# A change to a kernel

A Trainium2 kernel in raw Bass. Each change is traced through the code before it is run; then its result is given, and at the end why.

## The inputs

From the reference program:

~~~python
D_MODEL = 1024
BATCH = 1
SEQ = 256
DEPTH = 2
MEM_LEN = 256
ATTN_HEADS = 8
ATTN_WIDTH = D_MODEL // 2
ATTN_HEAD_DIM = ATTN_WIDTH // ATTN_HEADS
POOL_GROUPS = 4
POOL_WIDTH = D_MODEL // 4
POOL_GROUP_DIM = POOL_WIDTH // POOL_GROUPS
POOL_WINDOWS = (2, 4, 8, 16)
CONV_GROUPS = 4
CONV_WIDTH = D_MODEL // 4
CONV_K = 3
MIX_WIDTH = ATTN_WIDTH + POOL_WIDTH + CONV_WIDTH
IN_SPLIT_WIDTHS = (ATTN_WIDTH, ATTN_WIDTH, ATTN_WIDTH, POOL_WIDTH, CONV_WIDTH, CONV_WIDTH, CONV_WIDTH)
IN_PROJ_WIDTH = sum(IN_SPLIT_WIDTHS)
DILATED_BRANCHES = ((128, 1), (512, 4), (2048, 16))
MAX_WINDOW = 2048
Q_BLOCK = 128
NEG_INF = -1e30
REL_BUCKETS = 32
REL_MAX_DIST = 128
XATTN_HEADS = 4
XATTN_HEAD_DIM = 128
XATTN_WIDTH = XATTN_HEADS * XATTN_HEAD_DIM
D_FF_DENSE = 2816
N_EXPERTS = 8
TOP_K = 2
D_FF_EXPERT = 3584
N_DENSE = (DEPTH + 1) // 2
N_MOE = DEPTH // 2
EPS = 1e-6
kernel_name = "hybrid_dilated_pool_conv_moe_trunk"
_drawn_inputs = setup_inputs
def setup_inputs(seed: int = 0) -> dict:
    key = jax.random.key(seed)
    ks = jax.random.split(key, 24)
    f32 = jnp.float32
    def w(k, shape, fan_in):
        return jax.random.normal(k, shape, f32) * (fan_in ** -0.5)
    def gain(k, shape):
        return 1.0 + 0.02 * jax.random.normal(k, shape, f32)
    return {
        "x": jax.random.normal(ks[0], (BATCH, SEQ, D_MODEL), f32),
        "mem": jax.random.normal(ks[1], (BATCH, MEM_LEN, D_MODEL), f32),
        "rel_bias": 0.5 * jax.random.normal(ks[2], (REL_BUCKETS, ATTN_HEADS), f32),
        "mem_norm_g": gain(ks[3], (D_MODEL,)),
        "mix_norm_g": gain(ks[4], (DEPTH, D_MODEL)),
        "w_in": w(ks[5], (DEPTH, D_MODEL, IN_PROJ_WIDTH), D_MODEL),
        "conv_w": w(ks[6], (DEPTH, CONV_K, CONV_WIDTH), CONV_K),
        "pool_w": w(ks[7], (DEPTH, POOL_GROUPS, POOL_GROUP_DIM, POOL_GROUP_DIM), POOL_GROUP_DIM),
        "pool_scale": gain(ks[8], (DEPTH, POOL_WIDTH)) + 0.1 * jax.random.normal(ks[9], (DEPTH, POOL_WIDTH), f32),
        "w_out": w(ks[10], (DEPTH, MIX_WIDTH, D_MODEL), MIX_WIDTH),
        "xattn_norm_g": gain(ks[11], (DEPTH, D_MODEL)),
        "wq_x": w(ks[12], (DEPTH, D_MODEL, XATTN_WIDTH), D_MODEL),
        "wkv_x": w(ks[13], (DEPTH, D_MODEL, 2 * XATTN_WIDTH), D_MODEL),
        "wo_x": w(ks[14], (DEPTH, XATTN_WIDTH, D_MODEL), XATTN_WIDTH),
        "ffn_norm_g": gain(ks[15], (DEPTH, D_MODEL)),
        "w13_dense": w(ks[16], (N_DENSE, D_MODEL, 2 * D_FF_DENSE), D_MODEL),
        "w2_dense": w(ks[17], (N_DENSE, D_FF_DENSE, D_MODEL), D_FF_DENSE),
        "router_w": w(ks[18], (N_MOE, D_MODEL, N_EXPERTS), D_MODEL),
        "w13_moe": w(ks[19], (N_MOE, N_EXPERTS, D_MODEL, 2 * D_FF_EXPERT), D_MODEL),
        "w2_moe": w(ks[20], (N_MOE, N_EXPERTS, D_FF_EXPERT, D_MODEL), D_FF_EXPERT),
        "final_norm_g": gain(ks[21], (D_MODEL,)),
    }
def setup_inputs(seed=0):
    import zlib
    import numpy as np
    out = dict(_drawn_inputs(seed))
    spreads = {}
    factors = {'mem_norm_g': 4.799, 'xattn_norm_g': 8.0, 'final_norm_g': 7.555, 'ffn_norm_g': 3.043}
    for name, (base, spread) in spreads.items():
        noise = np.random.default_rng([zlib.crc32(name.encode()), seed]).standard_normal(out[name].shape)
        drawn = base * np.exp(spread * noise) if base else spread * noise
        out[name] = __import__('jax').numpy.asarray(drawn.astype(out[name].dtype))
    for name, factor in factors.items():
        out[name] = (out[name] * factor).astype(out[name].dtype)
    return out
~~~

## The kernel

This version passes the check below. Parts that the changes do not touch are left out, as marked.

~~~python
from contextlib import ExitStack
import numpy as np
import concourse.bass as bass
from concourse import mybir
F32, F32R, I32, BF16 = mybir.dt.float32, mybir.dt.float32r, mybir.dt.int32, mybir.dt.bfloat16
ACT = mybir.ActivationFunctionType
ALU = mybir.AluOpType
AX = mybir.AxisListType
P = 128
D = 1024
KD = D // P
T = 256
NT = T // P
DEPTH = 2
# ... lines 15 to 25 left out
FE = 3584
NE = 8
OVER = 3
ITEMS = NE + OVER
FT = 512
UNIT = 2048
RAW = 6
SPLIT = 3
LAYER_UNITS = 24
DENSE_UNITS = 36
ITEM_UNITS = 6 * (FE // FT)
DENSE_STEPS = FD // FT
ITEM_STEPS = FE // FT
MOE_BASE = DEPTH * LAYER_UNITS + DENSE_UNITS
# ... lines 40 to 67 left out
class Chain:
    def __init__(self, eng, sem):
        self.eng, self.sem, self.base, self.n = eng, sem, 0, 0
# ... lines 71 to 74 left out
    def wait(self):
        self.eng.wait_ge(self.sem, self.base + self.n)
    def link(self, ins):
        self.step(ins)
        self.wait()
    def restart(self, base):
# ... lines 81 to 89 stand in the diff
    with ExitStack() as ctx:
        _build(nc, io, ctx)
def _build(nc, io, ctx):
    def sb(name, shape, dt=F32):
        return ctx.enter_context(nc.sbuf_tensor(name, shape, dt))
    sems = {}
    def sem(name):
        if name not in sems:
# ... lines 98 to 105 stand in the diff
    xT_lo = sb("xT_lo", [P, KD, T], F32R)
    memT_hi = sb("memT_hi", [P, KD, T], F32R)
    memT_lo = sb("memT_lo", [P, KD, T], F32R)
    yT_hi = sb("yT_hi", [P, KD, T], F32R)
    yT_lo = sb("yT_lo", [P, KD, T], F32R)
    g_row = sb("g_row", [P, D])
    bias = sb("bias", [P, HEADS, T])
    qk = sb("qk", [P, 2, PAIRS, T])
# ... lines 114 to 150 left out
    first = sb("first", [P, OVER + 1])
# ... lines 152 to 154 left out
    S = prob[:, 0, 0:NT * P].rearrange("p (t r) -> p t r", t=NT)
    Sg = prob[:, 1, 0:NT * P].rearrange("p (t r) -> p t r", t=NT)
    SgT = probT[:, 0, 0:NT * P].rearrange("p (t r) -> p t r", t=NT)
    bank = [ctx.enter_context(nc.psum_tensor(f"bank{i}", [P, 512], F32)) for i in range(8)]
    skew = nc.dram_tensor("skew", [HEADS, P, SKEW_W], F32, kind="Internal")
    ident = mats[:, 0, :]
    before = mats[:, 1, :]
# ... lines 162 to 171 left out
    y_sb = qk_flat[:, 1024:2048]
    xgT_hi = yT_hi[:, 4:8, :].rearrange("p k t -> p (k t)").rearrange("p (k r) -> p k r", k=KD)
    xgT_lo = yT_lo[:, 4:8, :].rearrange("p k t -> p (k t)").rearrange("p (k r) -> p k r", k=KD)
    bias_flat = bias[:, :, :].rearrange("p h c -> p (h c)")
    def skew_stage(h):
        if h < 5:
            return bias_flat[:, h * SKEW_W:(h + 1) * SKEW_W]
# ... lines 179 to 187 stand in the diff
    @block.sync
    def _(sp):
        def load(st, u, src, width=UNIT):
            hold(sp, "raw_free", st.upto(u))
            dst = raw[:, u % RAW, 0:width]
            n = src.shape[-1]
            sp.dma_start(dst.rearrange("p (k c) -> p k c", c=n), src).then_inc(sem(f"raw{u % RAW}"), 16)
        def rows(w, k0, kn, c0, cn):
            return w.rearrange("(k p) c -> p k c", p=P)[:, k0:k0 + kn, c0:c0 + cn] if isinstance(c0, int) \
                else w.rearrange("(k p) c -> p k c", p=P)[:, k0:k0 + kn, bass.ds(c0, cn)]
        def up_units(st, u, w, width, col):
            for m in range(2):
                load(st, u + m, rows(w, 4 * m, 4, col, width), 4 * width)
        def down_units(st, u, w, j, half=False):
# ... lines 202 to 249 left out
        n_items = sp.value_load(info[0:1, 0:1], min_val=NE, max_val=ITEMS)
# ... lines 251 to 260 left out
    def _(pool):
# ... lines 262 to 285 left out
        with pool.Fori(0, DEPTH) as l:
            load_gain(l * 3 + 1, gain(io["mix_norm_g"], l))
            hold(pool, "x_ready", l * 3 + 1)
# ... lines 289 to 296 left out
        load_gain(3 * DEPTH + 1, gain(io["final_norm_g"]))
    @block.scalar
# ... lines 299 to 307 stand in the diff
            act.wait_ge(sem("square_act"), m + 1)
            act.wait_ge(sem("square_dve"), m + 1)
            act.activation(lnv[:, :], ss[:, :], ACT.Ln, scale=1.0 / D, bias=eps_col[:, 0:1])\
# ... lines 311 to 313 left out
            for i in range(4 if banks else 0):
                t, half = i // 2, i % 2
                act.wait_ge(sem("xT_mm"), m * 4 + i + 1)
                act.activation(dst[:, 4 * half:4 * half + 4, t * P:(t + 1) * P], banks4(banks[i]), ACT.Copy)\
                    .then_inc(sem("xT_hi"), 1)
        def silu_tiles(width, tiles, g_bank):
            for t in range(tiles):
                act.activation(hid[:, t, 0:width], bank[g_bank + t][:, 0:width], ACT.Silu)\
                    .then_inc(sem("silu"), 1)
        def hidT_hi(width, tiles, g_bank):
            for t in range(tiles):
                n = width // P
                act.activation(yT_hi[:, 0:n, t * P:(t + 1) * P], banks4(g_bank + t)[:, 0:n, :], ACT.Copy)\
                    .then_inc(sem("hidT_hi"), 1)
        act.wait_ge(sem("consts"), 1)
# ... lines 329 to 340 stand in the diff
                hi(st, u)
            used(act, st, 1)
            for b in range(2):
                act.activation(qk[:, 0, 2 * b:2 * b + 2, :], bank[4 + b][:, :].rearrange("p (c t) -> p c t", c=2),
                               ACT.Copy, scale=DH ** -0.5).then_inc(sem("q_sb"), 1)
            for u in range(4, 8):
                hi(st, u)
            used(act, st, 5)
            for t in range(NT):
                act.activation(v[:, t, :], bank[t][:, :], ACT.Copy).then_inc(sem("v_sb"), 1)
            hi(st, 8)
# ... lines 352 to 359 left out
            for b in range(2):
                act.activation(yT_hi[:, 4 + b, :], bank[2][:, b * T:(b + 1) * T], ACT.Copy, scale=pool_s[:, b:b + 1])\
                    .then_inc(sem("yT_hi"), 1)
            act.wait_ge(sem("conv_y"), l1)
            act.activation(yT_hi[:, 6:8, :], conv_y, ACT.Copy).then_inc(sem("yT_hi"), 1)
            for h in range(HEADS):
                act.wait_ge(sem("logits"), l * HEADS + h + 1)
                for t, (a, b) in enumerate(((0, P), (P, 3 * P))):
                    act.activation(prob[:, h % 2, a:b], prob[:, h % 2, a:b], ACT.Exp, bias=nmx[:, h % 2, t:t + 1],
                                   accum_out=den[:, t, h:h + 1]).then_inc(sem("exp"), 1)
            for t in range(NT):
                act.wait_ge(sem("yTok_mm"), l * 2 + t + 1)
# ... lines 372 to 377 stand in the diff
            used(act, st, 15)
            for b in range(2):
                act.activation(qk[:, 1, 2 * b:2 * b + 2, :], bank[4 + b][:, :].rearrange("p (c t) -> p c t", c=2),
                               ACT.Copy).then_inc(sem("xk_sb"), 1)
            hi(st, 18)
            hi(st, 19)
            used(act, st, 17)
            for t in range(NT):
                act.activation(v[:, t, :], bank[6 + t][:, :], ACT.Copy).then_inc(sem("xv_sb"), 1)
            used(act, st, 19)
            for b in range(2):
                act.activation(qk[:, 0, 2 * b:2 * b + 2, :], bank[4 + b][:, :].rearrange("p (c t) -> p c t", c=2),
                               ACT.Copy).then_inc(sem("xq_sb"), 1)
            for h in range(XHEADS):
# ... lines 392 to 394 left out
                for t in range(NT):
                    act.activation(prob[:, h % 2, t * T:(t + 1) * T], bank[6 + h % 2][:, t * T:(t + 1) * T], ACT.Exp,
                                   scale=XSCALE, bias=nmx[:, h % 2, t:t + 1],
                                   accum_out=den[:, t, h:h + 1]).then_inc(sem("xexp"), 1)
            for t in range(NT):
                act.wait_ge(sem("xyT_mm"), l * 2 + t + 1)
# ... lines 401 to 410 stand in the diff
                silu_tiles(FT, NT, 2)
                with act.Fori(1, DENSE_STEPS) as j:
                    sj = Stream(LAYER_UNITS + (j - 1) * 6, LAYER_UNITS // RAW + (j - 1))
                    hi(sj, 4)
                    hi(sj, 5)
                    act.wait_ge(sem("hidT_mm"), j)
                    hidT_hi(FT, NT, 2)
                    for u in range(6, 10):
                        hi(sj, u)
                    used(act, sj, 7)
# ... lines 421 to 429 left out
                hi(st, e + 5)
                used(act, st, e + 3)
                silu_tiles(FT // 2, NT, 2)
                hi(st, e + 6, 1024)
                act.wait_ge(sem("hidT_mm"), DENSE_STEPS + 1)
                hidT_hi(FT // 2, NT, 2)
                hi(st, e + 7, 1024)
            act.nop()
        act.wait_ge(sem("router_in"), 32)
        act.activation(router_hi[:, :, :], router[:, :, :], ACT.Copy).then_inc(sem("router_hi"), 1)
        act.wait_ge(sem("top_diff"), 1)
# ... lines 441 to 458 stand in the diff
                    sj = Stream(i * ITEM_UNITS + (j - 1) * 6 + MOE_BASE,
                                i * (ITEM_UNITS // RAW) + (j - 1) + MOE_BASE // RAW)
                    hi(sj, 4)
                    hi(sj, 5)
                    act.wait_ge(sem("hidT_mm"), i * ITEM_STEPS + j + MO)
                    hidT_hi(FT, 1, 2)
                    for u in range(6, 10):
                        hi(sj, u)
                    used(act, sj, 7)
                    silu_tiles(FT, 1, 2)
                e = 4 + 6 * (ITEM_STEPS - 1)
                hi(st, e)
                hi(st, e + 1)
# ... lines 472 to 490 stand in the diff
            dve.tensor_tensor_reduce(xn[:, 0, :], src[:, 0, :], src[:, 0, :], 1.0, 0.0, ALU.mult, ALU.add,
                                     ss[:, 0:1]).then_inc(sem("square_dve"), 1)
            dve.wait_ge(sem("square_dve"), m + 1)
            dve.wait_ge(sem("rstd_guess"), m + 1)
            c.step(dve.tensor_scalar(nw[:, 0, :], ss[:, :], 1.0 / D, EPS, ALU.mult, ALU.add))
            c.link(dve.tensor_tensor(nw[:, 1, :], r0[:, :], r0[:, :], ALU.mult))
            c.link(dve.tensor_tensor(nw[:, 2, :], nw[:, 0, :], nw[:, 1, :], ALU.mult))
            c.link(dve.tensor_scalar(nw[:, 1, :], nw[:, 2, :], -0.5, 1.5, ALU.mult, ALU.add))
# ... lines 499 to 503 left out
            for i in range(4 if banks else 0):
                t, half = i // 2, i % 2
# ... lines 506 to 515 stand in the diff
        def gate_tiles(width, tiles, silus):
            for t in range(tiles):
                dve.wait_ge(sem("silu"), silus + (t + 1))
                dve.tensor_tensor(hid[:, t, 0:width], hid[:, t, 0:width], bank[t][:, 0:width], ALU.mult)\
                    .then_inc(sem("hid_ready"), 1)
        def hidT_lo(width, tiles, g_bank, his):
            n = width // P
            for t in range(tiles):
# ... lines 524 to 530 stand in the diff
        c.step(dve.memset(pool_a[:, :, :], 0.0))
        c.step(dve.memset(pool_b[:, :, :], 0.0))
# ... lines 533 to 537 left out
        norm(0, mem_sb, (0, 1, 2, 3), memT_hi, memT_lo)
        dve.wait_ge(sem("x_in"), 16)
        dve.sem_inc(sem("x_ready"), 1)
        head = c.n
        with dve.Fori(0, DEPTH) as l:
# ... lines 543 to 569 left out
            dve.tensor_tensor(pooled, pooled, u_pool, ALU.subtract).then_inc(sem("pooled"), 1)
# ... lines 571 to 585 left out
            for b in range(2):
                dve.wait_ge(sem("yT_hi"), l * 5 + 2)
                dve.scalar_tensor_tensor(yT_lo[:, 4 + b, :], bank[2][:, b * T:(b + 1) * T], pool_s[:, b:b + 1],
                                         yT_hi[:, 4 + b, :].bitcast(F32), ALU.mult, ALU.subtract)\
                    .then_inc(sem("yT_lo"), 1)
            dve.wait_ge(sem("yT_hi"), l * 5 + 3)
            dve.wait_ge(sem("conv_y"), l1)
            rest(yT_lo[:, 6:8, :], conv_y, yT_hi[:, 6:8, :]).then_inc(sem("yT_lo"), 1)
# ... lines 594 to 621 left out
            for t in range(NT):
                dve.wait_ge(sem("yT_hi"), l * 5 + 4 + t)
                s = (slice(None), slice(0, 4), slice(t * P, (t + 1) * P))
# ... lines 625 to 631 stand in the diff
                lo(st, u)
            for i in range(XHEADS + 1):
# ... lines 634 to 656 left out
            for t in range(NT):
                dve.wait_ge(sem("xyT_hi"), l * 2 + t + 1)
                s = (slice(None), slice(0, 4), slice(t * P, (t + 1) * P))
# ... lines 660 to 666 stand in the diff
                st = Stream(LAYER_UNITS, LAYER_UNITS // RAW)
                for u in range(4):
                    lo(st, u)
                gate_tiles(FT, NT, 0)
                with dve.Fori(1, DENSE_STEPS) as j:
                    sj = Stream(LAYER_UNITS + (j - 1) * 6, LAYER_UNITS // RAW + (j - 1))
                    lo(sj, 4)
                    lo(sj, 5)
                    hidT_lo(FT, NT, 2, (j - 1) * NT)
                    for u in range(6, 10):
                        lo(sj, u)
                    gate_tiles(FT, NT, j * NT)
                e = 4 + 6 * (DENSE_STEPS - 1)
                lo(st, e, 1024)
                lo(st, e + 1, 1024)
                hidT_lo(FT, NT, 2, (DENSE_STEPS - 1) * NT)
                lo(st, e + 2, 1024)
                lo(st, e + 3, 1024)
                lo(st, e + 4)
                lo(st, e + 5)
                gate_tiles(FT // 2, NT, DENSE_STEPS * NT)
# ... lines 688 to 694 stand in the diff
        dve.wait_ge(sem("router_in"), 32)
        dve.wait_ge(sem("router_hi"), 1)
# ... lines 697 to 710 left out
        dve.tensor_tensor(top[:, 1, :], top[:, 4, :], top[:, 0, :], ALU.subtract).then_inc(sem("top_diff"), 1)
        dve.tensor_tensor(mask[:, :, :], sel1[:, :, :], sel2[:, :, :], ALU.add).then_inc(sem("mask"), 1)
# ... lines 713 to 742 left out
        dve.tensor_copy(info[0:1, :], first[0:1, :]).then_inc(sem("info_ready"), 1)
        dve.wait_ge(sem("info_ready"), 1)
        n_items = dve.value_load(info[0:1, 0:1], min_val=NE, max_val=ITEMS)
        def select(out, places_of, with_gate):
            for t in range(NT):
                if with_gate:
                    last = dve.tensor_scalar(out[:, t, :], iota, places_of[:, 0, t:t + 1], places_of[:, 1, t:t + 1],
                                             ALU.is_equal, ALU.mult)
                else:
                    last = dve.tensor_scalar(out[:, t, :], iota, places_of[:, 0, t:t + 1], None, ALU.is_equal)
            return last
        def gathered_lo(i):
            for b in range(2):
# ... lines 756 to 761 stand in the diff
        routed = head + DEPTH * DVE_LAYER + c.n
        MO = DENSE_STEPS + 1
        MT = NT * MO
        ITEM_CHAIN = 1
        with dve.Fori(0, ITEMS) as i:
# ... lines 767 to 774 stand in the diff
                dve.wait_ge(sem("gather_mm"), i * 2 + 2)
                select(S, now[:, 1, :, :], False).then_inc(sem("select"), 1)
                with dve.Fori(1, ITEM_STEPS) as j:
                    sj = Stream(i * ITEM_UNITS + (j - 1) * 6 + MOE_BASE,
                                i * (ITEM_UNITS // RAW) + (j - 1) + MOE_BASE // RAW)
                    lo(sj, 4)
                    lo(sj, 5)
                    hidT_lo(FT, 1, 2, i * ITEM_STEPS + (j - 1) + MT)
                    for u in range(6, 10):
                        lo(sj, u)
                    gate_tiles(FT, 1, i * ITEM_STEPS + j + MT)
                e = 4 + 6 * (ITEM_STEPS - 1)
                lo(st, e)
                lo(st, e + 1)
                hidT_lo(FT, 1, 2, i * ITEM_STEPS + (ITEM_STEPS - 1) + MT)
                dve.wait_ge(sem("select_mm"), i + 1)
# ... lines 791 to 806 stand in the diff
    @block.tensor
    def _(pe):
        def passes(out, hi_l, lo_l, hi_r, lo_r, start, stop):
# ... lines 810 to 839 stand in the diff
                for half in range(2):
                    for k in range(4):
# ... lines 842 to 848 stand in the diff
        for h in range(HEADS):
            pe.matmul(bank[h][:, 0:SKEW_W], rel[:, h:h + 1].broadcast_to([BUCKETS + 1, P]), table[:, :],
# ... lines 851 to 853 left out
        with pe.Fori(0, DEPTH) as l:
            l1 = l + 1
            st = Stream(l * (LAYER_UNITS + DENSE_UNITS), l * ((LAYER_UNITS + DENSE_UNITS) // RAW))
            xs = (xT_hi, xT_lo)
            pe.wait_ge(sem("xT_lo"), l * 12 + 4)
            norm(l * 3 + 1, (0, 1, 2, 3))
            pe.wait_ge(sem("xT_lo"), l * 12 + 8)
            features_out(st, 0, 0, xs, (4, 5), True, False)
# ... lines 862 to 869 stand in the diff
            features_out(st, 8, 0, xs, (4, 5), True, False)
            features_out(st, 9, 4, xs, (4, 5), False, True)
            hold(pe, "params_in", l * 48 + 64)
            hold(pe, "pooled", l1)
            for b in range(2):
                for g in range(2):
                    r = slice(g * 64, g * 64 + 64)
                    mm = pe.matmul(bank[2][r, b * T:(b + 1) * T], pool_w[r, b, :], pooled[r, b, :],
                                   start=True, stop=True)
            mm.then_inc(sem("pool_mm"), 1)
# ... lines 880 to 882 left out
            for i in range(HEADS + 2):
# ... lines 884 to 892 left out
                if 1 <= i <= HEADS:
# ... lines 894 to 897 left out
                    for b in range(3):
                        mm = pe.transpose(bank[h % 2][:, b * P:(b + 1) * P], prob[:, h % 2, b * P:(b + 1) * P], ident)
                    mm.then_inc(sem("probT_mm"), 1)
                if i >= 2:
                    h = i - 2
                    pe.wait_ge(sem("probT_sb"), l * HEADS + h + 1)
                    d = slice(h * DH, (h + 1) * DH)
# ... lines 905 to 909 left out
            for t in range(NT):
                pe.wait_ge(sem("y_tok"), l * 2 + t + 1)
                for k in range(4):
# ... lines 913 to 929 stand in the diff
            features_out(st, 19, 4, xs, (4, 5), False, True)
            pe.wait_ge(sem("xv_sb"), l1 * 2)
            pe.wait_ge(sem("xq_sb"), l1 * 2)
            for i in range(XHEADS + 2):
                if i < XHEADS:
# ... lines 935 to 937 left out
                    for t in range(NT):
                        mm = pe.matmul(bank[6 + h % 2][:, t * T:(t + 1) * T], qk[:, 0, h, t * P:(t + 1) * P],
                                       qk[:, 1, h, :], start=True, stop=True)
                    mm.then_inc(sem("xlogits_mm"), 1)
                if 1 <= i <= XHEADS:
# ... lines 943 to 946 left out
                    for b in range(4):
                        mm = pe.transpose(bank[h % 2][:, b * P:(b + 1) * P], prob[:, h % 2, b * P:(b + 1) * P], ident)
                    mm.then_inc(sem("xprobT_mm"), 1)
                if i >= 2:
# ... lines 951 to 953 left out
                    for t in range(NT):
                        for b in range(2):
                            a = (2 * t + b) * P
                            mm = pe.matmul(bank[2 + t][:, d], probT[:, h % 2, a:a + P], v[:, b, d],
                                           start=(b == 0), stop=(b == 1))
                    mm.then_inc(sem("xpv_mm"), 1)
            for t in range(NT):
                pe.wait_ge(sem("xy_tok"), l * 2 + t + 1)
                for k in range(4):
                    mm = pe.transpose(bank[4 + t][:, k * P:(k + 1) * P], y_tok[:, t, k * P:(k + 1) * P], ident)
# ... lines 964 to 970 stand in the diff
            def up(st, u, ks, width, xs, banks):
# ... lines 972 to 996 stand in the diff
            with pe.If(l < 1):
                st = Stream(LAYER_UNITS, LAYER_UNITS // RAW)
                clear((4, 5, 6, 7))
                up(st, 0, None, FT, xs, (0, 1))
                up(st, 2, None, FT, xs, (2, 3))
                with pe.Fori(1, DENSE_STEPS) as j:
                    sj = Stream(LAYER_UNITS + (j - 1) * 6, LAYER_UNITS // RAW + (j - 1))
                    pe.wait_ge(sem("hid_ready"), j * NT)
                    up(sj, 4, lambda: turn(FT, NT), FT, xs, (0, 1))
                    pe.wait_ge(sem("hidT_lo"), j * NT)
                    up(sj, 6, None, FT, xs, (2, 3))
                    down(sj, 8, NT)
                e = 4 + 6 * (DENSE_STEPS - 1)
                pe.wait_ge(sem("hid_ready"), DENSE_STEPS * NT)
                up(st, e, lambda: turn(FT, NT), FT // 2, xs, (0, 1))
                pe.wait_ge(sem("hidT_lo"), DENSE_STEPS * NT)
                up(st, e + 2, None, FT // 2, xs, (2, 3))
                down(st, e + 4, NT)
# ... lines 1015 to 1021 stand in the diff
            out, r = bank[0][:, t * NE:(t + 1) * NE], slice(t * P, (t + 1) * P)
            for k in range(KD):
                passes(out, xT_hi[:, k, r], xT_lo[:, k, r], router_hi[:, k, :], router_lo[:, k, :],
                       k == 0, False)
                mm = pe.matmul(out, xT_lo[:, k, r], router_lo[:, k, :], start=False, stop=(k == KD - 1),
                               skip_group_check=True)
        mm.then_inc(sem("router_mm"), 1)
# ... lines 1029 to 1035 left out
        n_items = pe.value_load(info[0:1, 0:1], min_val=NE, max_val=ITEMS)
        def gather(i):
            pe.wait_ge(sem("select"), i + 1)
            for b in range(2):
                for k in range(4):
                    a = (4 * b + k) * P
                    for t in range(NT):
# ... lines 1043 to 1048 stand in the diff
        gs = (xgT_hi, xgT_lo)
        with pe.Fori(0, ITEMS) as i:
# ... lines 1051 to 1058 stand in the diff
                                i * (ITEM_UNITS // RAW) + (j - 1) + MOE_BASE // RAW)
                    pe.wait_ge(sem("hid_ready"), i * ITEM_STEPS + j + MT)
                    up(sj, 4, lambda: turn(FT, 1), FT, gs, (0,))
                    pe.wait_ge(sem("hidT_lo"), i * ITEM_STEPS + j + MT)
                    up(sj, 6, None, FT, gs, (2,))
                    down(sj, 8, 1)
# ... lines 1065 to 1067 left out
                for t in range(NT):
                    mm = pe.transpose(bank[1][:, t * P:(t + 1) * P], Sg[:, t, :], ident)
                mm.then_inc(sem("select_mm"), 1)
# ... lines 1071 to 1085 stand in the diff
def kernel(**inputs):
    import concourse.bacc as bacc
# ... lines 1088 to 1099 left out
~~~

## The check

Each version is built for the chip and then run in the instruction-level simulator with its race detector on. The run must end, and the outputs must be finite and agree with the reference within bounds. A version can fail by a data race, a semaphore race, a deadlock, NaN or inf, wrong values, a read of memory that it has not written, or a refusal by the build. The simulator fills memory that was never written with NaN and refuses most reads of bytes that still belong to an earlier tile. The race detector takes semaphore waits and drains, with what follows from them, as order. Queue order serves between TensorE's matmuls and transposes, except in the row-tile case below; on another engine it does not order a compute instruction's write after an earlier compute instruction's read, whatever the distance. It also counts as data races, when nothing orders them, two engines on one PSUM bank and 32-partition quadrant, reads included; two matmuls from different row tiles of one tiling mode into one bank and quadrant; and two Pool instructions in which different Q7 cores both read or both write the same 16 partitions, the cores being counted from each operand's start partition. A wait on an engine's compute instruction covers its earlier compute instructions. Most reads of SBUF or PSUM bytes last written under another tensor's name are refused, padding included.

## Change 1, to the kernel above

~~~diff
--- before.py
+++ after.py
@@ -81,9 +81,9 @@
         self.base, self.n = base, 0
 class Stream:
     def __init__(self, first, rounds):
-        self.first, self.rounds = first, rounds
-    def upto(self, u):
-        return self.first + (u + 1)
+        self.halves, self.rounds = first * 2, rounds
+    def upto(self, u, half=1):
+        return self.halves + (2 * u + half + 1)
     def landed(self, u):
         return (self.rounds + (u // RAW + 1)) * 16
 def build(nc, io):
@@ -98,8 +98,8 @@
             sems[name] = ctx.enter_context(nc.semaphore(name))
         return sems[name]
     raw = sb("raw", [P, RAW, UNIT])
-    w_hi = sb("w_hi", [P, SPLIT, UNIT], F32R)
-    w_lo = sb("w_lo", [P, SPLIT, UNIT], F32R)
+    w_hi = sb("w_hi", [P, SPLIT, 2, UNIT // 2], F32R)
+    w_lo = sb("w_lo", [P, SPLIT, 2, UNIT // 2], F32R)
     x = sb("x", [P, NT, D])
     xn = sb("xn", [P, NT, D])
     xT_hi = sb("xT_hi", [P, KD, T], F32R)
@@ -179,9 +179,10 @@
         return (prob[:, h - 5, 0:SKEW_W] if h < 7 else probT[:, 0, 0:SKEW_W])
     def banks4(b):
         return bank[b][:, :].rearrange("p (k t) -> p k t", t=P)
+    SCATTER = (3, 1, 6, 7)
     block = ctx.enter_context(nc.Block())
     def used(eng, st, u):
-        eng.wait_ge(sem("unit_used"), st.upto(u) + SPLIT)
+        eng.wait_ge(sem("unit_used"), st.upto(u) + 2 * SPLIT)
     def hold(eng, name, count):
         eng.wait_ge(sem(name), count)
         eng.sem_inc(sem("held"), 1)
@@ -299,9 +300,11 @@
     def _(act):
         def hi(st, u, width=UNIT):
             act.wait_ge(sem(f"raw{u % RAW}"), st.landed(u))
-            act.wait_ge(sem("unit_used"), st.upto(u))
-            act.activation(w_hi[:, u % SPLIT, 0:width], raw[:, u % RAW, 0:width], ACT.Copy)\
-                .then_inc(sem("unit_hi"), 1)
+            n = width // 2
+            for half in range(2):
+                act.wait_ge(sem("unit_used"), st.upto(u, half))
+                act.activation(w_hi[:, u % SPLIT, half, 0:n], raw[:, u % RAW, half * n:(half + 1) * n], ACT.Copy)\
+                    .then_inc(sem("unit_hi"), 1)
         def norm(m, src, banks, dst):
             act.activation(xn[:, 1, :], src[:, 1, :], ACT.Square, accum_out=ss[:, 1:2])\
                 .then_inc(sem("square_act"), 1)
@@ -329,12 +332,14 @@
         for h in range(0, HEADS, 2):
             act.wait_ge(sem("skew_mm"), h + 1)
             act.activation(skew_stage(h), bank[h][:, 0:SKEW_W], ACT.Copy).then_inc(sem("skew_rows"), 1)
+        act.preload_act_table_set("natural_log_exp_and_others")
         act.wait_ge(sem("mem_in"), 16)
         norm(0, mem_sb, (0, 1, 2, 3), memT_hi)
         act.wait_ge(sem("x_in"), 16)
         with act.Fori(0, DEPTH) as l:
             l1 = l + 1
             st = Stream(l * (LAYER_UNITS + DENSE_UNITS), l * ((LAYER_UNITS + DENSE_UNITS) // RAW))
+            act.preload_act_table_set("natural_log_exp_and_others")
             act.wait_ge(sem("x_ready"), l * 3 + 1)
             norm(l * 3 + 1, x, (0, 1, 2, 3), xT_hi)
             for u in range(4):
@@ -372,6 +377,7 @@
                 act.activation(yT_hi[:, 0:4, t * P:(t + 1) * P], banks4(6 + t), ACT.Copy).then_inc(sem("yT_hi"), 1)
             for u in range(13, 17):
                 hi(st, u)
+            act.preload_act_table_set("natural_log_exp_and_others")
             act.wait_ge(sem("x_ready"), l * 3 + 2)
             norm(l * 3 + 2, x, (0, 1, 2, 3), xT_hi)
             hi(st, 17)
@@ -401,10 +407,12 @@
                 act.activation(yT_hi[:, 0:4, t * P:(t + 1) * P], banks4(4 + t), ACT.Copy).then_inc(sem("xyT_hi"), 1)
             for u in range(20, 24):
                 hi(st, u, 1024)
+            act.preload_act_table_set("natural_log_exp_and_others")
             act.wait_ge(sem("x_ready"), l * 3 + 3)
             norm(l * 3 + 3, x, (4, 5, 6, 7), xT_hi)
             with act.If(l < 1):
                 st = Stream(LAYER_UNITS, LAYER_UNITS // RAW)
+                act.preload_act_table(ACT.Silu)
                 for u in range(4):
                     hi(st, u)
                 used(act, st, 3)
@@ -441,18 +449,28 @@
         act.activation(top[:, 2, :], top[:, 1, :], ACT.Exp).then_inc(sem("top_exp"), 1)
         act.wait_ge(sem("info_ready"), 1)
         n_items = act.value_load(info[0:1, 0:1], min_val=NE, max_val=ITEMS)
+        act.preload_act_table(ACT.Silu)
         def gathered_hi(i):
             for b in range(2):
                 act.wait_ge(sem("gather_mm"), i * 2 + b + 1)
                 act.activation(xgT_hi[:, 4 * b:4 * b + 4, :], banks4(6 + b), ACT.Copy).then_inc(sem("gather_hi"), 1)
+        def rows_out(i):
+            act.wait_ge(sem("unit_used"), i * (2 * ITEM_UNITS) + 2 * (MOE_BASE + SPLIT))
+            for col in range(2):
+                act.activation(y_sb[:, col * 512:(col + 1) * 512], bank[4 + col][:, :], ACT.Copy)\
+                    .then_inc(sem("rows_sb"), 1)
         gathered_hi(0)
         MO = DENSE_STEPS + 1
         MT = NT * MO
         with act.Fori(0, ITEMS) as i:
             with act.If(n_items > i):
                 st = Stream(i * ITEM_UNITS + MOE_BASE, i * (ITEM_UNITS // RAW) + MOE_BASE // RAW)
-                for u in range(4):
-                    hi(st, u)
+                hi(st, 0)
+                hi(st, 1)
+                with act.If(i > 0):
+                    rows_out(i)
+                hi(st, 2)
+                hi(st, 3)
                 used(act, st, 3)
                 silu_tiles(FT, 1, 2)
                 with act.Fori(1, ITEM_STEPS) as j:
@@ -472,19 +490,21 @@
                 act.wait_ge(sem("hidT_mm"), i * ITEM_STEPS + ITEM_STEPS + MO)
                 hidT_hi(FT, 1, 2)
                 gathered_hi(i + 1)
-                used(act, st, e + 1)
-                act.activation(y_sb[:, 512:1024], bank[5][:, :], ACT.Copy).then_inc(sem("rows_sb"), 1)
             act.nop()
+        rows_out(n_items)
+        act.preload_act_table_set("natural_log_exp_and_others")
         act.wait_ge(sem("x_final"), 1)
         norm(3 * DEPTH + 1, x, None, None)
     @block.vector
     def _(dve):
         c = Chain(dve, sem("dve_step"))
         def lo(st, u, width=UNIT):
-            dve.wait_ge(sem("unit_hi"), st.upto(u))
-            dve.tensor_tensor(w_lo[:, u % SPLIT, 0:width], raw[:, u % RAW, 0:width],
-                              w_hi[:, u % SPLIT, 0:width].bitcast(F32), ALU.subtract)\
-                .then_inc(sem("raw_free"), 1)
+            n = width // 2
+            for half in range(2):
+                dve.wait_ge(sem("unit_hi"), st.upto(u, half))
+                dve.tensor_tensor(w_lo[:, u % SPLIT, half, 0:n], raw[:, u % RAW, half * n:(half + 1) * n],
+                                  w_hi[:, u % SPLIT, half, 0:n].bitcast(F32), ALU.subtract)\
+                    .then_inc(sem("raw_free"), 1)
         def rest(out, src, hi_part):
             return dve.tensor_tensor(out, src, hi_part.bitcast(F32), ALU.subtract)
         def norm(m, src, banks, dst_hi, dst_lo):
@@ -506,10 +526,10 @@
                 dve.wait_ge(sem("xT_hi"), m * 4 + i + 1)
                 s = (slice(None), slice(4 * half, 4 * half + 4), slice(t * P, (t + 1) * P))
                 rest(dst_lo[s], banks4(banks[i]), dst_hi[s]).then_inc(sem("xT_lo"), 1)
-        def add_to_x(st, u, first_bank):
-            used(dve, st, u)
-            for t in range(NT):
-                for col in range(2):
+        def add_to_x(st, units, first_bank):
+            for col in range(2):
+                used(dve, st, units[col])
+                for t in range(NT):
                     s = slice(col * 512, (col + 1) * 512)
                     last = dve.tensor_tensor(x[:, t, s], x[:, t, s], bank[first_bank + 2 * col + t][:, :], ALU.add)
             last.then_inc(sem("x_ready"), 1)
@@ -524,7 +544,7 @@
                 dve.wait_ge(sem("hidT_hi"), his + (t + 1))
                 s = (slice(None), slice(0, n), slice(t * P, (t + 1) * P))
                 rest(yT_lo[s], banks4(g_bank + t)[:, 0:n, :], yT_hi[s]).then_inc(sem("hidT_lo"), 1)
-        dve.sem_inc(sem("raw_free"), RAW)
+        dve.sem_inc(sem("raw_free"), 2 * RAW)
         dve.memset(eps_col[:, :], EPS).then_inc(sem("consts"), 1)
         dve.memset(zeros[:, :], 0.0).then_inc(sem("zeros"), 1)
         c.step(dve.memset(conv_u[:, :, :], 0.0))
@@ -625,7 +645,7 @@
                 rest(yT_lo[s], banks4(6 + t), yT_hi[s]).then_inc(sem("yT_lo"), 1)
             for u in range(13, 17):
                 lo(st, u)
-            add_to_x(st, 13, 0)
+            add_to_x(st, (12, 13), 0)
             dve.wait_ge(sem("x_ready"), l * 3 + 2)
             norm(l * 3 + 2, x, (0, 1, 2, 3), xT_hi, xT_lo)
             for u in range(17, 20):
@@ -660,7 +680,7 @@
                 rest(yT_lo[s], banks4(4 + t), yT_hi[s]).then_inc(sem("xyT_lo"), 1)
             for u in range(20, 24):
                 lo(st, u, 1024)
-            add_to_x(st, 23, 0)
+            add_to_x(st, (21, 23), 0)
             dve.wait_ge(sem("x_ready"), l * 3 + 3)
             norm(l * 3 + 3, x, (4, 5, 6, 7), xT_hi, xT_lo)
             with dve.If(l < 1):
@@ -688,7 +708,7 @@
                 lo(st, e + 6, 1024)
                 hidT_lo(FT // 2, NT, 2, DENSE_STEPS * NT)
                 lo(st, e + 7, 1024)
-                add_to_x(st, e + 7, 4)
+                add_to_x(st, (e + 7, e + 7), 4)
             dve.nop()
         assert c.n == DVE_LAYER, c.n
         c.restart(head + DEPTH * DVE_LAYER)
@@ -756,6 +776,12 @@
                 dve.wait_ge(sem("gather_hi"), i * 2 + b + 1)
                 rest(xgT_lo[:, 4 * b:4 * b + 4, :], banks4(6 + b), xgT_hi[:, 4 * b:4 * b + 4, :])\
                     .then_inc(sem("gather_lo"), 1)
+        def add_rows(i):
+            for n in range(4):
+                t, s = n // 2, slice(n % 2 * 512, (n % 2 + 1) * 512)
+                dve.wait_ge(sem(f"scatter_mm{n}"), i)
+                dve.tensor_tensor(x[:, t, s], x[:, t, s], bank[SCATTER[n]][:, :], ALU.add)\
+                    .then_inc(sem("scatter_add"), 1)
         dve.wait_ge(sem("dve_step"), head + DEPTH * DVE_LAYER + c.n)
         select(S, places[:, 0, :, :], False).then_inc(sem("select"), 1)
         gathered_lo(0)
@@ -767,8 +793,11 @@
             with dve.If(n_items > i):
                 c.restart(i * ITEM_CHAIN + routed)
                 st = Stream(i * ITEM_UNITS + MOE_BASE, i * (ITEM_UNITS // RAW) + MOE_BASE // RAW)
-                for u in range(4):
+                for u in range(3):
                     lo(st, u)
+                with dve.If(i > 0):
+                    add_rows(i)
+                lo(st, 3)
                 gate_tiles(FT, 1, i * ITEM_STEPS + MT)
                 c.link(dve.tensor_copy(now[:, :, :, :], places[:, bass.ds(i, 2), :, :]))
                 select(Sg, now[:, 0, :, :], True).then_inc(sem("select_gated"), 1)
@@ -791,16 +820,9 @@
                 dve.tensor_copy(SgT[:, :, :], bank[1][:, 0:NT * P].rearrange("p (t r) -> p t r", t=NT))\
                     .then_inc(sem("SgT"), 1)
                 gathered_lo(i + 1)
-                used(dve, st, e + 1)
-                dve.tensor_copy(y_sb[:, 0:512], bank[4][:, :]).then_inc(sem("rows_sb_dve"), 1)
-                for n in range(4):
-                    t, col = n // 2, n % 2
-                    dve.wait_ge(sem("scatter_mm"), i * 4 + n + 1)
-                    s = slice(col * 512, (col + 1) * 512)
-                    dve.tensor_tensor(x[:, t, s], x[:, t, s], bank[(3, 1)[n % 2]][:, :], ALU.add)\
-                        .then_inc(sem("scatter_add"), 1)
-                hold(dve, "scatter_add", i * 4 + 4)
             dve.nop()
+        add_rows(n_items)
+        hold(dve, "scatter_add", n_items * 4)
         dve.sem_inc(sem("x_final"), 1)
         c.restart(n_items * ITEM_CHAIN + routed)
         norm(3 * DEPTH + 1, x, None, None, None)
@@ -810,30 +832,31 @@
             pe.matmul(out, hi_l, hi_r, start=start, stop=False, skip_group_check=True)
             pe.matmul(out, hi_l, lo_r, start=False, stop=False, skip_group_check=True)
             return pe.matmul(out, lo_l, hi_r, start=False, stop=stop, skip_group_check=True)
-        def unit(st, u):
-            pe.wait_ge(sem("raw_free"), st.upto(u) + RAW)
-            return w_hi[:, u % SPLIT, :], w_lo[:, u % SPLIT, :]
-        def tokens_out(st, u, k0, kn, width, xs, banks, first, last, done=None):
-            h, lo_ = unit(st, u)
+        def halves(st, u):
+            for half in range(2):
+                pe.wait_ge(sem("raw_free"), st.upto(u, half) + 2 * RAW)
+                yield half, w_hi[:, u % SPLIT, half, :], w_lo[:, u % SPLIT, half, :]
+        def tokens_out(st, u, kn, width, xs, banks, first, last):
             x_hi, x_lo, k_x = xs
-            for t, b in enumerate(banks):
-                for k in range(kn):
-                    s, r = slice(k * width, (k + 1) * width), slice(t * P, (t + 1) * P)
-                    mm = passes(bank[b][:, 0:width], x_hi[:, k_x + k, r], x_lo[:, k_x + k, r], h[:, s], lo_[:, s],
-                                first and k == 0, last and k == kn - 1)
-            mm.then_inc(sem("unit_used"), 1)
-            return mm
+            n = kn // 2
+            for half, h, lo_ in halves(st, u):
+                for t, b in enumerate(banks):
+                    for k in range(n):
+                        s, r = slice(k * width, (k + 1) * width), slice(t * P, (t + 1) * P)
+                        kx = k_x + half * n + k
+                        mm = passes(bank[b][:, 0:width], x_hi[:, kx, r], x_lo[:, kx, r], h[:, s], lo_[:, s],
+                                    first and half == 0 and k == 0, last and half == 1 and k == n - 1)
+                mm.then_inc(sem("unit_used"), 1)
         def features_out(st, u, k0, xs, banks, first, last):
-            h, lo_ = unit(st, u)
             x_hi, x_lo = xs
-            for cb in range(4):
-                out = bank[banks[cb // 2]][:, (cb % 2) * T:(cb % 2) * T + T]
-                for k in range(4):
-                    s = slice(k * 512 + cb * P, k * 512 + (cb + 1) * P)
-                    mm = passes(out, h[:, s], lo_[:, s], x_hi[:, k0 + k, :], x_lo[:, k0 + k, :],
-                                first and k == 0 and cb % 2 == 0, last and k == 3)
-            mm.then_inc(sem("unit_used"), 1)
-            return mm
+            for half, h, lo_ in halves(st, u):
+                for cb in range(4):
+                    out = bank[banks[cb // 2]][:, (cb % 2) * T:(cb % 2) * T + T]
+                    for k in range(2):
+                        s, kx = slice(k * 512 + cb * P, k * 512 + (cb + 1) * P), k0 + 2 * half + k
+                        mm = passes(out, h[:, s], lo_[:, s], x_hi[:, kx, :], x_lo[:, kx, :],
+                                    first and half == 0 and k == 0 and cb % 2 == 0, last and half == 1 and k == 1)
+                mm.then_inc(sem("unit_used"), 1)
         def norm(m, banks):
             for t in range(NT):
                 pe.wait_ge(sem("xn_ready"), m * NT + t + 1)
@@ -842,7 +865,7 @@
                         a = (4 * half + k) * P
                         mm = pe.transpose(bank[banks[2 * t + half]][:, k * P:(k + 1) * P], xn[:, t, a:a + P], ident)
                     mm.then_inc(sem("xT_mm"), 1)
-        pe.sem_inc(sem("unit_used"), SPLIT)
+        pe.sem_inc(sem("unit_used"), 2 * SPLIT)
         pe.wait_ge(sem("mats_in"), 16)
         pe.wait_ge(sem("zeros"), 1)
         pe.wait_ge(sem("table_in"), 32)
@@ -862,8 +885,8 @@
             features_out(st, 1, 4, xs, (4, 5), False, True)
             features_out(st, 2, 0, xs, (6, 7), True, False)
             features_out(st, 3, 4, xs, (6, 7), False, True)
-            tokens_out(st, 4, 0, 4, 512, (xT_hi, xT_lo, 0), (0, 1), True, False)
-            tokens_out(st, 5, 0, 4, 512, (xT_hi, xT_lo, 4), (0, 1), False, True)
+            tokens_out(st, 4, 4, 512, (xT_hi, xT_lo, 0), (0, 1), True, False)
+            tokens_out(st, 5, 4, 512, (xT_hi, xT_lo, 4), (0, 1), False, True)
             features_out(st, 6, 0, xs, (2, 3), True, False)
             features_out(st, 7, 4, xs, (2, 3), False, True)
             pe.wait_ge(sem("q_sb"), l1 * 2)
@@ -913,17 +936,17 @@
                     mm = pe.transpose(bank[6 + t][:, k * P:(k + 1) * P], y_tok[:, t, k * P:(k + 1) * P], ident)
                 mm.then_inc(sem("yTok_mm"), 1)
             pe.wait_ge(sem("yT_lo"), l * 5 + 3)
-            tokens_out(st, 10, 0, 4, 512, (yT_hi, yT_lo, 4), (0, 1), True, False)
-            tokens_out(st, 11, 0, 4, 512, (yT_hi, yT_lo, 4), (2, 3), True, False)
+            tokens_out(st, 10, 4, 512, (yT_hi, yT_lo, 4), (0, 1), True, False)
+            tokens_out(st, 11, 4, 512, (yT_hi, yT_lo, 4), (2, 3), True, False)
             pe.wait_ge(sem("yT_lo"), l * 5 + 5)
-            tokens_out(st, 12, 0, 4, 512, (yT_hi, yT_lo, 0), (0, 1), False, True)
-            tokens_out(st, 13, 0, 4, 512, (yT_hi, yT_lo, 0), (2, 3), False, True)
+            tokens_out(st, 12, 4, 512, (yT_hi, yT_lo, 0), (0, 1), False, True)
+            tokens_out(st, 13, 4, 512, (yT_hi, yT_lo, 0), (2, 3), False, True)
             ms = (memT_hi, memT_lo)
             features_out(st, 14, 0, ms, (4, 5), True, False)
             features_out(st, 15, 4, ms, (4, 5), False, True)
-            tokens_out(st, 16, 0, 4, 512, (memT_hi, memT_lo, 0), (6, 7), True, False)
+            tokens_out(st, 16, 4, 512, (memT_hi, memT_lo, 0), (6, 7), True, False)
             norm(l * 3 + 2, (0, 1, 2, 3))
-            tokens_out(st, 17, 0, 4, 512, (memT_hi, memT_lo, 4), (6, 7), False, True)
+            tokens_out(st, 17, 4, 512, (memT_hi, memT_lo, 4), (6, 7), False, True)
             pe.wait_ge(sem("xT_lo"), l * 12 + 12)
             pe.wait_ge(sem("xk_sb"), l1 * 2)
             features_out(st, 18, 0, xs, (4, 5), True, False)
@@ -964,7 +987,7 @@
                 mm.then_inc(sem("xyT_mm"), 1)
             pe.wait_ge(sem("xyT_lo"), l1 * 2)
             for n in range(4):
-                tokens_out(st, 20 + n, 0, 2, 512, (yT_hi, yT_lo, 2 * (n % 2)), (2 * (n // 2), 2 * (n // 2) + 1),
+                tokens_out(st, 20 + n, 2, 512, (yT_hi, yT_lo, 2 * (n % 2)), (2 * (n // 2), 2 * (n // 2) + 1),
                            n % 2 == 0, n % 2 == 1)
             norm(l * 3 + 3, (4, 5, 6, 7))
             pe.wait_ge(sem("xT_lo"), l * 12 + 16)
@@ -972,25 +995,24 @@
                 for m in range(2):
                     if m == 1 and ks is not None:
                         ks()
-                    tokens_out(st, u + m, 0, 4, width, (xs[0], xs[1], 4 * m), banks, m == 0, m == 1)
+                    tokens_out(st, u + m, 4, width, (xs[0], xs[1], 4 * m), banks, m == 0, m == 1)
             def turn(width, tiles):
                 for t in range(tiles):
                     for k in range(width // P):
                         mm = pe.transpose(bank[2 + t][:, k * P:(k + 1) * P], hid[:, t, k * P:(k + 1) * P], ident)
                 mm.then_inc(sem("hidT_mm"), 1)
-            def down(st, u, tiles, half=False, last=False):
-                n = 1 if half else 2
+            def down(st, u, tiles, short=False, last=False):
                 for m in range(2):
-                    h, lo_ = unit(st, u + m)
-                    for t in range(tiles):
-                        for k in range(n):
+                    for half, h, lo_ in halves(st, u + m):
+                        k = m if short else 2 * m + half
+                        for t in range(tiles):
                             r = slice(t * P, (t + 1) * P)
-                            for col in range(2):
-                                s = slice(k * D + col * 512, k * D + (col + 1) * 512)
+                            for col in ((half,) if short else (0, 1)):
+                                s = slice(0, 512) if short else slice(col * 512, (col + 1) * 512)
                                 b = bank[4 + (2 * col + t if tiles == 2 else col)]
-                                mm = passes(b[:, :], yT_hi[:, m * n + k, r], yT_lo[:, m * n + k, r], h[:, s], lo_[:, s],
-                                            False, last and m == 1 and k == n - 1)
-                    mm.then_inc(sem("unit_used"), 1)
+                                mm = passes(b[:, :], yT_hi[:, k, r], yT_lo[:, k, r], h[:, s], lo_[:, s],
+                                            False, last and m == 1 and (short or half == 1))
+                        mm.then_inc(sem("unit_used"), 1)
             def clear(banks):
                 for b in banks:
                     pe.matmul(bank[b][:, :], zeros[:, 0:P], zeros[:, :], start=True, stop=False, skip_group_check=True)
@@ -1015,7 +1037,7 @@
                 pe.wait_ge(sem("hid_ready"), (DENSE_STEPS + 1) * NT)
                 turn(FT // 2, NT)
                 pe.wait_ge(sem("hidT_lo"), (DENSE_STEPS + 1) * NT)
-                down(st, e + 6, NT, half=True, last=True)
+                down(st, e + 6, NT, short=True, last=True)
             pe.nop()
         pe.wait_ge(sem("router_lo"), 1)
         for t in range(NT):
@@ -1043,6 +1065,13 @@
                         mm = pe.matmul(bank[6 + b][:, k * P:(k + 1) * P], xn[:, t, a:a + P], S[:, t, :],
                                        start=(t == 0), stop=(t == NT - 1))
                 mm.then_inc(sem("gather_mm"), 1)
+        def scatter(i):
+            pe.wait_ge(sem("rows_sb"), i * 2)
+            pe.wait_ge(sem("SgT"), i)
+            for n in range(4):
+                t, col = n // 2, n % 2
+                pe.matmul(bank[SCATTER[n]][:, :], SgT[:, t, :], y_sb[:, col * 512:(col + 1) * 512],
+                          start=True, stop=True).then_inc(sem(f"scatter_mm{n}"), 1)
         gather(0)
         MO = DENSE_STEPS + 1
         MT = NT * MO
@@ -1051,8 +1080,10 @@
             with pe.If(n_items > i):
                 st = Stream(i * ITEM_UNITS + MOE_BASE, i * (ITEM_UNITS // RAW) + MOE_BASE // RAW)
                 pe.wait_ge(sem("gather_lo"), i * 2 + 2)
+                up(st, 0, None, FT, gs, (0,))
+                with pe.If(i > 0):
+                    scatter(i)
                 clear((4, 5))
-                up(st, 0, None, FT, gs, (0,))
                 up(st, 2, None, FT, gs, (2,))
                 with pe.Fori(1, ITEM_STEPS) as j:
                     sj = Stream(i * ITEM_UNITS + (j - 1) * 6 + MOE_BASE,
@@ -1071,15 +1102,8 @@
                 gather(i + 1)
                 pe.wait_ge(sem("hidT_lo"), i * ITEM_STEPS + ITEM_STEPS + MT)
                 down(st, 4 + 6 * (ITEM_STEPS - 1), 1, last=True)
-                pe.wait_ge(sem("rows_sb"), i + 1)
-                pe.wait_ge(sem("rows_sb_dve"), i + 1)
-                for n in range(4):
-                    t, col = n // 2, n % 2
-                    if n >= 2:
-                        pe.wait_ge(sem("scatter_add"), i * 4 + n - 1)
-                    pe.matmul(bank[(3, 1)[n % 2]][:, :], SgT[:, t, :], y_sb[:, col * 512:(col + 1) * 512],
-                              start=True, stop=True).then_inc(sem("scatter_mm"), 1)
             pe.nop()
+        scatter(n_items)
 _INPUTS = ("x", "mem", "rel_bias", "mem_norm_g", "mix_norm_g", "w_in", "conv_w", "pool_w", "pool_scale", "w_out",
            "xattn_norm_g", "wq_x", "wkv_x", "wo_x", "ffn_norm_g", "w13_dense", "w2_dense", "router_w", "w13_moe",
            "w2_moe", "final_norm_g")
~~~

### Trace

1. The hunks in diff order.
 - `Stream`: counts become halves, `2*u + half + 1`.
 - `w_hi`/`w_lo`: reshaped to `[P, SPLIT, 2, 1024]`, same bytes.
 - `SCATTER = (3, 1, 6, 7)` is new; `used` adds `2 * SPLIT`.
 - `hi`, `lo`: two instructions per unit, on `unit_hi` and `raw_free`.
 - Activation table preloads are added on the scalar engine.
 - `rows_out` moves both bank 4 and 5 copies to the scalar engine, in the next item; `rows_sb` counts 2 per item.
 - `add_to_x` takes a unit per column half.
 - Initial counts become `2 * RAW` and `2 * SPLIT`.
 - `add_rows` uses `scatter_mm0..3`, run one item late and once after the loop.
 - PE: `halves`, `tokens_out`, `features_out`, `down` are rewritten; `scatter` writes banks 3, 1, 6, 7, in the next item and once after the loop.

2. Does the half accounting hold? For `hi`, `unit_used >= 2u+half+1` with 6 preset means 2(u-3)+half+1 halves consumed. At u=0 it passes at once. At u=3, half 0, it needs 7, so one half used, which is unit 0 half 0 in the same slot. `lo` waits `unit_hi` at the matching half. PE waits `raw_free >= 2u+half+1+12`, so that half's `lo` is done. `load` waits `2u+2` against 12 preset: unit 6 needs 14, both halves of unit 0 freed. ITEM_UNITS 42 and MOE_BASE 84 are divisible by 3 and 6. The counting closes.

3. Do the matmuls read the right columns?
 - Full `tokens_out`: n=2, half 1 has kx = k_x+2 and k_x+3, columns 0 to 1023 of the half.
 - Width 256: raw width 1024, half 512, two rows of 256.
 - Units 20-23: kn=2, one row per half.
 - `down`: 2048 is two rows of 1024, so half is k and k = 2m+half.
 - Short: 1024 is one row, half is the column half, `slice(0, 512)`, k = m.
 
 All match what `hi` wrote. Nothing unwritten is read.

4. Is accumulation kept? In `features_out`, start occurs only at half 0, k 0, even cb. The Trainium skill's PSUM page says a first_mm clears the bank's bits, and a later flagless matmul overwrites where they are clear. The odd cb therefore overwrites first, and half 1 accumulates. `tokens_out` starts once per bank. This closes.

5. `add_to_x(st, (12, 13), 0)`: banks 0, 1 finish with unit 12 and banks 2, 3 with unit 13. With (21, 23), n=0,1 go to banks 0, 1 and n=2,3 to 2, 3. While DVE reads banks 0, 1, PE may be writing 2, 3: different banks. No conflict.

6. Can the new item order deadlock? Item i: ACT does `hi` 0 and 1, then `rows_out(i)` waits `84*i + 174`, which is all of item i-1 plus the preset 6. PE finished that item, runs units 0, 1, then waits `rows_sb >= 2i`. DVE does `lo` 0, 1, then 2 after ACT's `hi(st, 2)`, then `add_rows(i)` waits `scatter_mm{n} >= i`. PE's scatter does not need unit 2. The chain moves. For i=1: `rows_sb` 2, each `scatter_mm` 1. After the loop with n_items=8: `rows_sb` 16, `scatter_mm` 8. Counts agree.

7. Middle items, bank by bank. Banks 4, 5: `clear` follows `scatter`, whose `rows_sb` wait covers ACT's reads. Bank 1: the `SgT` read is covered by `wait_ge(sem("SgT"), i)`. Banks 6, 7: their last readers are `gathered_hi` and `gathered_lo`, and PE's `gather_lo >= i*2 + 2` at the item's top covers both, as DVE waits `gather_hi`. `add_rows` reads of 3, 1, 6, 7 precede `lo(st, 3)`, and PE's wait on unit 3 orders later writes after them. `y_sb` is rewritten only after `unit_used` shows matmuls later than the scatter. `SgT` is rewritten after `select_mm`, again later on PE than the scatter. All closed inside the loop.

8. Does the call after the loop keep the same cover for banks 6 and 7? In the last item, i = n_items-1, PE runs `gather(i + 1)`, writing banks 6 and 7. ACT reads them in `gathered_hi(n_items)`, DVE in `gathered_lo(n_items)`: `rest(xgT_lo[...], banks4(6 + b), xgT_hi[...])`. PE then runs `down` on units 40, 41 and leaves the loop for `scatter(n_items)`. No `gather_lo` wait stands there; its only waits are `rows_sb >= 2*n_items` and `SgT >= n_items`.

9. Do those two waits imply the DVE reads? `SgT` is incremented by the `tensor_copy` that the DVE issues just before `gathered_lo(i + 1)`; it covers earlier work only. `rows_sb` comes from ACT, after `gathered_hi` in its stream, so ACT's reads are covered. ACT's own late waits are `gather_mm`, `hidT_mm`, `unit_used`, all from PE. PE's `down` waits `raw_free` for `lo(st, e + 1)` and `hidT_lo`, both earlier on DVE than the `SgT` copy. No wait reaches a DVE instruction after `gathered_lo(n_items)`. The left-out lines before the `select_mm` transposes stand before the gather and cannot wait for its readers.

10. So PE's third and fourth final matmuls, `bank[6]` and `bank[7]` with start=True, are unordered against DVE's reads of the same banks, all four quadrants. DVE waits only for `gather_hi`, which ACT posts before `rows_out`. The Trainium skill's PSUM page names this pair, a TensorE write and a VectorE read on one bank and quadrant, as a collision. In time DVE probably ends first, but the detector goes by waits. The old scatter used banks 3 and 1, which `gathered_lo` never touched.

11. Remaining places. The table preloads touch no tensors, and a set holding both exp and ln is named in the skill. Two more semaphores in net, small. `rows_out` and `add_rows` use engines legal for PSUM. `hold` on `scatter_add` at `n_items * 4` matches four per item.

12. Forecast: the halving and the delayed scatter count out correctly, but the trailing `scatter(n_items)` writes banks 6 and 7 with no order after DVE's last `gathered_lo`. That missing order exists on every schedule, so a data race report is expected.

Verdict before the run: it fails with a data race (chance of passing: 7 in 100).

### Result

The version failed with a data race.

~~~text
PsumBankConflict: PSUM bank conflict (core 0): PE WRITE(bank6) and the earlier DVE READ(bank6) both use PSUM bank 6, partitions 0-31, and nothing orders them: the earlier instruction is DVE instruction #1434 and engine PE is only synchronized with DVE instructions through #1433.
Prior Instruction I-2834 : DVE TensorTensor wait:S[gather_hi]>=R[DVE_tmp_2831] out=[dt.float32r@yT_lo_set+1024:[[2048, 128], [1, 512]]] in=[dt.float32@bank6_set:[[512, 128], [1, 512]], dt.float32@yT_hi_set+1024:[[2048, 128], [1, 512]]] op=AluOpType.subtract  update:S[gather_lo]++1
Current Instruction I-5173 :  PE Matmult out=[dt.float32@bank6_set:[[512, 128], [1, 512]]] in=[dt.float32@qk_set+1024:[[2048, 128], [1, 512]], dt.float32@probT_set+128:[[1024, 128], [1, 128]]] start_tensor_calc=True stop_tensor_calc=True tile_size=(128, 128) tile_position=(0, 0)  update:S[scatter_mm2]++1
~~~

## Trying a fix

Steps 8 to 10 found this. DVE #1434 is the last item's `gathered_lo` read of bank 6; the sync through #1433 ends at the `SgT` copy. I-5173 is the trailing scatter's `scatter_mm2` matmul. Its `scatter_mm3` sibling leaves bank 7 equally open.

~~~diff
--- before.py
+++ after.py
@@ -1104,4 +1104,5 @@
                 down(st, 4 + 6 * (ITEM_STEPS - 1), 1, last=True)
             pe.nop()
+        pe.wait_ge(sem("gather_lo"), n_items * 2 + 2)
         scatter(n_items)
 _INPUTS = ("x", "mem", "rel_bias", "mem_norm_g", "mix_norm_g", "w_in", "conv_w", "pool_w", "pool_scale", "w_out",
~~~

`gathered_lo(0)` posts two and each item two more, so `n_items * 2 + 2` is reached exactly when the last reads of banks 6 and 7 end. Those reads need only gathers and `gather_hi`, both ahead of the trailing scatter, so no deadlock arises. Inside the loop the item's top wait already covers them. The remaining risk is a fault in the final additions or normalization that this report hid, or values that the stopped run never compared. Chance of passing: 88 in 100.

The patched version passed the check.

The run confirms that the wait removes the reported conflict and that no further fault shows; the patched version was not run on a chip. The patch cures the fault. It also holds the trailing matmuls into banks 3 and 1, which do not need it; before n=2 in `scatter` would serve too. In the text before the patched run, "the last reads of banks 6 and 7" is false: `add_rows(n_items)` reads both later, after the trailing scatter.

## Why change 1 failed

The check's rule decides the case: two engines on one PSUM bank and quadrant need an order by waits. The Trainium skill's PSUM page states the hazard for silicon too: a TensorE write and a VectorE read there at once raise `PSUM_COLLISION`. Before the change, these lines were protected. The scatter used banks 3 and 1, and `pe.wait_ge(sem("rows_sb_dve"), i + 1)` waited for a DVE copy issued after `gathered_lo(i + 1)`, so it covered those reads too. The change moved two of the matmuls to banks 6 and 7 and removed that wait. The code lacks the order on a chip as well; whether the two overlap in time there is not run.

The trace in hindsight. Steps 8 to 10 decided it, and they hold.

Step 1 is inexact in one clause: of the bank 4 and 5 copies only bank 4's changes engine, as the removed `act.activation(y_sb[:, 512:1024], bank[5][:, :], ACT.Copy)` was on the scalar engine already.

The patched version's pass settles the doubts about half counts, deadlock and accumulation for the simulator. Step 9 set aside left-out lines by their place before the gather, which the result supports.

To carry over. When a loop's tail work is moved to the next trip's head plus one call after the loop, list the waits that the head gives it, and check that the call after the loop has each one that its own accesses need, or another order in its place, especially where the work also moves to new PSUM banks. When a wait is removed, list also the earlier instructions of that engine that it covered.
